# A change to a kernel

A Trainium2 kernel in raw Bass for eight cores. Each change is traced through the code before it is run; then its result is given, and at the end why.

## The inputs

From the reference program:

~~~python
D_MODEL = 1024
BATCH = 8
SEQ = 2048
DEPTH = 1
HEAD_DIM = 64
ATTN_GROUPS = ((128, 1), (512, 4), (2048, 16))
HEADS_PER_GROUP = 8
N_HEADS = HEADS_PER_GROUP * len(ATTN_GROUPS)
ATTN_WIDTH = N_HEADS * HEAD_DIM
ATTN_OUT = HEADS_PER_GROUP * HEAD_DIM
POOL_WINDOWS = (2, 4, 8, 16)
POOL_WIDTH = D_MODEL // 2
POOL_GROUP = POOL_WIDTH // len(POOL_WINDOWS)
D_FF = ((8 * D_MODEL // 3 + 255) // 256) * 256
ROPE_THETA = 10000.0
RMS_EPS = 1e-6
Q_BLOCK = 64
NEG_INF = -1e30
IN_SPLITS = (POOL_WIDTH, ATTN_WIDTH, ATTN_WIDTH, ATTN_WIDTH, D_MODEL, D_MODEL)
IN_WIDTH = sum(IN_SPLITS)
kernel_name = "hybrid_pool_dilated_attn_gated_encoder"
def setup_inputs(seed: int = 0) -> dict:
    key = jax.random.key(seed)
    ks = jax.random.split(key, 16)
    f32 = jnp.float32
    def w(k, shape, fan_in):
        return jax.random.normal(k, shape, f32) * (fan_in ** -0.5)
    def gain(k):
        return 1.0 + 0.05 * jax.random.normal(k, (DEPTH, D_MODEL), f32)
    return {
        "x": jax.random.normal(ks[0], (BATCH, SEQ, D_MODEL), f32),
        "norm_mix_pre": gain(ks[1]),
        "w_in": w(ks[2], (DEPTH, D_MODEL, IN_WIDTH), D_MODEL),
        "w_pool_grp": w(ks[3], (DEPTH, len(POOL_WINDOWS), POOL_GROUP, POOL_GROUP), POOL_GROUP),
        "pool_scale": 1.0 + 0.1 * jax.random.normal(ks[4], (DEPTH, POOL_WIDTH), f32),
        "w_pool_br": w(ks[5], (DEPTH, POOL_WIDTH, D_MODEL), POOL_WIDTH),
        "w_attn_br": w(ks[6], (DEPTH, ATTN_OUT, D_MODEL), ATTN_OUT),
        "w_out": w(ks[7], (DEPTH, D_MODEL, D_MODEL), D_MODEL),
        "norm_mix_post": gain(ks[8]),
        "norm_ffn_pre": gain(ks[9]),
        "w_ffn_gate": w(ks[10], (DEPTH, D_MODEL, D_FF), D_MODEL),
        "w_ffn_up": w(ks[11], (DEPTH, D_MODEL, D_FF), D_MODEL),
        "w_ffn_down": w(ks[12], (DEPTH, D_FF, D_MODEL), D_FF),
        "norm_ffn_post": gain(ks[13]),
    }
~~~

## The kernel

This version passes the check below. Parts that the changes do not touch are left out, as marked.

~~~python
import numpy as np
from contextlib import ExitStack
import concourse.bass as bass
import concourse.mybir as mybir
from concourse.bass_utils import run_bass_kernel_spmd
F32 = mybir.dt.float32
BF16 = mybir.dt.bfloat16
ALU = mybir.AluOpType
AF = mybir.ActivationFunctionType
S = 2048
D = 1024
NT = 16
# ... lines 13 to 17 left out
ARENA_WORDS = 52900
_CACHE = {}
class Tracker:
# ... lines 21 to 26 left out
        self.seen = {e: {} for e in self.q}
# ... lines 28 to 35 left out
    def _deps(self, reads, writes):
        deps = []
        for r in reads:
            t = self.lastw.get(r)
            if t:
                deps.append(t)
        for w in writes:
            t = self.lastw.get(w)
            if t:
                deps.append(t)
            deps.extend(self.readers.get(w, {}).items())
        return deps
    def _waits(self, eng, deps):
        need = {}
        for (s, v) in deps:
            if eng == "pe" and s == "pe":
                continue
            if s == "pe" and v > self.cnt["pe"]:
                raise AssertionError("wait on a future PE mark")
            if self.seen[eng].get(s, 0) < v:
                need[s] = max(need.get(s, 0), v)
        for s, v in need.items():
            self.seen[eng][s] = v
            sem = self.sem[s]
            self.log.append((eng, "wait", s, v))
            self.q[eng].append(lambda e, sem=sem, v=v: e.wait_ge(sem, v))
# ... lines 62 to 68 left out
    def op(self, eng, fn, reads=(), writes=(), mark=True):
        psr = tuple(r for r in reads if isinstance(r, tuple) and r[0] == "ps")
        if psr:
            writes = tuple(writes) + psr
        self._waits(eng, self._deps(reads, writes))
        if mark:
            self.cnt[eng] += 1
            sem = self.sem[eng]
            self.q[eng].append(lambda e, fn=fn, sem=sem: fn(e).then_inc(sem, 1))
            tok = (eng, self.cnt[eng])
        else:
            self.q[eng].append(lambda e, fn=fn: fn(e))
            tok = (eng, self.cnt[eng] + 1)
        self.log.append((eng, "op", tok, mark))
        self._record(tok, reads, writes)
    def dma(self, qeng, key, fn, reads=(), writes=()):
        if key not in self.sem:
            self._mk(key)
        self._waits(qeng, self._deps(reads, writes))
# ... lines 88 to 95 left out
    def inherit(self, new, old):
        got = {}
        for o in old:
            t = self.lastw.get(o)
            for s, v in ([t] if t else []) + list(self.readers.get(o, {}).items()):
                got[s] = max(got.get(s, 0), v)
        for n in new:
            d = self.readers.setdefault(n, {})
            for s, v in got.items():
                d[s] = max(d.get(s, 0), v)
    def barrier(self):
        deps = [(s, c) for s, c in self.cnt.items() if c > 0]
        for eng in self.q:
            self._waits(eng, deps)
def build_program(dbg=None, stop_after=99):
    nc = bass.Bass("TRN2", target_bir_lowering=False)
    def din(name, shape):
        return nc.dram_tensor(name, list(shape), F32, kind="ExternalInput").ap()
    x = din("x", (S, D))
    w_u = din("w_u", (128, 4096))
    w_qk = din("w_qk", (24, 128, 1024))
    w_v = din("w_v", (6, 128, 2048))
    w_gt = din("w_gt", (16, 128, 1024))
    w_pgrp = din("w_pgrp", (512, 128))
    pscale = din("pscale", (128, 4))
    w_pbr = din("w_pbr", (512, D))
    w_abr = din("w_abr", (512, D))
    w_out = din("w_out", (D, D))
    gains = din("gains", (4, D))
# ... lines 125 to 131 stand in the diff
    dbg_out = {}
    if dbg:
        for name, shape in dbg.items():
            dbg_out[name] = nc.dram_tensor("dbg_" + name, list(shape), F32, kind="ExternalOutput").ap()
    with ExitStack() as es:
        arena = es.enter_context(nc.sbuf_tensor("arena", [128, ARENA_WORDS], F32))
        ps = es.enter_context(nc.psum_tensor("ps", [128, 4096], F32))
        tk = Tracker(nc, es)
        _CACHE['tk'] = tk
        def f32v(off, n):
            return arena[:, off:off + n]
        def bfv(off, nwords):
            return arena[:, off:off + nwords].bitcast(BF16)
        def bank(k, n=1):
            return ps[:, k * 512:(k + n) * 512]
        def MM(out, lhsT, rhs, start=True, stop=True, reads=(), writes=(), mark=False, shared=False):
            if shared:
                tk.op("pe", lambda e: e.matmul(out, lhsT=lhsT, rhs=rhs, start=start, stop=stop, skip_group_check=True),
                      reads, writes, mark)
            else:
                tk.op("pe", lambda e: e.matmul(out, lhsT=lhsT, rhs=rhs, start=start, stop=stop), reads, writes, mark)
        def TR(out, in_, reads=(), writes=(), mark=False):
            tk.op("pe", lambda e: e.transpose(out, in_, ident), reads, writes, mark)
        def ACT(out, in_, func, reads=(), writes=(), scale=None, accum_out=None):
            kw = {}
            if scale is not None:
                kw["scale"] = scale
            if accum_out is not None:
                kw["accum_out"] = accum_out
            tk.op("act", lambda e: e.activation(out=out, in_=in_, func=func, **kw), reads, writes)
        def TT(out, in0, in1, op, reads=(), writes=(), eng="dve"):
            tk.op(eng, lambda e: e.tensor_tensor(out=out, in0=in0, in1=in1, op=op), reads, writes)
        def STT(out, in0, scalar, in1, op0, op1, reads=(), writes=()):
# ... lines 165 to 172 left out
        def VCOPY(out, in_, reads=(), writes=()):
            tk.op("dve", lambda e: e.tensor_copy(out=out, in_=in_), reads, writes)
        def RCP(out, in_, reads=(), writes=()):
            tk.op("dve", lambda e: e.reciprocal(out=out, in_=in_), reads, writes)
        def MEMSET(out, val, reads=(), writes=()):
            tk.op("dve", lambda e: e.memset(out, val), reads, writes)
        def DMA(qeng, key, out, in_, reads=(), writes=()):
            tk.dma(qeng, key, lambda e: e.dma_start(out=out, in_=in_), reads, writes)
        dump_n = [0]
        def DUMP(name, src, res):
            if name in dbg_out:
                tk.barrier()
                dst = dbg_out[name]
                DMA("pool", "c0", dst, src, reads=res, writes=("dbg" + name,))
                tk.barrier()
        O_HT = 0
        O_C1 = 8192
        O_SM = 13312
        A = 13824
        hT = bfv(O_HT, 8192).rearrange("p (c t) -> p c t", c=8)
# ... lines 193 to 197 left out
        O_V = A + 4096
        O_QK = A + 16384
        O_WR = A + 28672
        O_WV = A + 32768
        O_CS = A + 34816
        oattnT = bfv(A, 4096).rearrange("p (j t) -> p j t", j=4)
        mixedT = bfv(O_CS, 4096).rearrange("p (g t) -> p g t", g=4)
        stat_i = [0]
        epsb = stat[:, 120:121]
        MEMSET(epsb, EPS, writes=("epsb",))
        st1 = stat[:, 56:104].rearrange("p (k i) -> p k i", k=3)
        MEMSET(st1[:, 0, :], 0.0, writes=tuple(("st1", i) for i in range(NT)))
# ... lines 210 to 223 left out
        band = bfv(O_C1 + 4608, 320).rearrange("p (g x) -> p g x", g=4)
        icnt = f32v(O_SM + 128, 64).rearrange("p (g v t) -> p g v t", g=4, v=2)
        wgrp = [bfv(o_, 64) for o_ in (O_C1 + 4928, O_C1 + 4992, O_C1 + 5056, O_SM + 192)]
        DMA("sp", "c0", f32v(O_SM, 128), c_pk[:, 0:128], writes=("smbf",))
# ... lines 228 to 236 stand in the diff
                DMA("sp", "c1", psc, pscale, writes=("psc",))
                DMA("sp", "c1", f32v(O_SM + 128, 64), c_icnt.partition_broadcast(128), writes=("C1i",))
                tk.retoken("c1", ("C1b", "psc", "C1i"))
        wring = [bfv(O_WR + i * 512, 512).rearrange("p (c f) -> p c f", c=8) for i in range(8)]
        Wv = [bfv(O_WV + i * 1024, 1024).rearrange("p (c f) -> p c f", c=8) for i in range(2)]
        units = [(jp, g) for jp in range(4) for g in range(3)]
        def issue_qk(u):
            jp, g = units[u]
            fc = g * 4 + jp
            for m in range(2):
                s_ = (u % 4) * 2 + m
                DMA("pool", "w%d" % s_, wring[s_].rearrange("p c f -> p (c f)"), w_qk[m * 12 + fc], writes=(("wr", s_),))
        def issue_v(w):
            DMA("pool", "v%d" % (w % 2), Wv[w % 2].rearrange("p c f -> p (c f)"), w_v[w], writes=(("Wv", w % 2),))
        xring = [f32v(O_V + 6144 + i * 1024, 1024) for i in range(6)]
# ... lines 252 to 259 stand in the diff
            sl = i % 6
            r = ("st1", i)
            ACT(hbf[i % 3], xring[sl], AF.Square, reads=(("xr", sl), r), writes=(("hbf", i % 3), r), accum_out=st1[:, 0, i:i + 1])
            tk.op("act", lambda e: e.activation(out=st1[:, 1, i:i + 1], in_=st1[:, 0, i:i + 1], func=AF.Ln, bias=epsb, scale=1.0 / D),
                  (r, "epsb"), (r,))
            ACT(st1[:, 2, i:i + 1], st1[:, 1, i:i + 1], AF.Exp, reads=(r,), writes=(r,), scale=-0.5)
        def p1_s2(i):
            sl = i % 6
            STT(hbf[i % 3], xring[sl], st1[:, 2, i:i + 1], g0, ALU.mult, ALU.mult, reads=(("xr", sl), ("st1", i), "g0"),
                writes=(("hbf", i % 3),))
        def p1_s3(i):
# ... lines 271 to 273 left out
            for c in range(8):
                TR(pb[:, c, :], hb[:, c * 128:(c + 1) * 128], reads=(("hbf", i % 3), "smbf"), writes=(("ps", k),),
                   mark=(c == 7))
        def p1_s4(i):
            k = i % 2
            pb = bank(k).bitcast(BF16).rearrange("p (c t) -> p c t", c=8)
            VCOPY(hT[:, :, i * 128:(i + 1) * 128], pb, reads=(("ps", k),), writes=(("hT", i),))
# ... lines 281 to 283 left out
        def p1_iter(t):
            for stg in reversed(range(4)):
                if 0 <= t - stg < NT:
                    P1[stg](t - stg)
            if t + 5 < NT:
                p1_s1(t + 5)
        HT_ALL = tuple(("hT", i) for i in range(NT))
        DUMP("hT", hT[:, 0, :], HT_ALL)
        def _rest():
# ... lines 293 to 296 left out
            cosT = [f32v(O_CS + q_ * 1024, 512) for q_ in range(4)]
            sinT = [f32v(O_CS + q_ * 1024 + 512, 512) for q_ in range(4)]
            Wu = bfv(O_WV, 2048).rearrange("p (c f) -> p c f", c=8)
            Wpb = bfv(O_WV, 2048).rearrange("p (g d) -> p g d", g=4)
            u2 = [bfv(O_V + 6144 + i * 1024, 1024).rearrange("p (i f) -> p i f", i=NT) for i in range(2)]
            gT = [bfv(o_, 1024) for o_ in (O_V + 8192, O_QK + 2048)]
            QT = [bfv(O_QK + s_ * 3072, 1024) for s_ in range(4)]
            KT = [[bfv(O_QK + s_ * 3072 + 1024 + h_ * 1024, 1024) for h_ in range(2)] for s_ in range(4)]
            Vf = [bfv(O_V + s_ * 3072, 3072) for s_ in range(4)]
# ... lines 306 to 311 stand in the diff
                    tk.op("pool", lambda e, o_=KT[s_][h_][z, :]: e.memset(o_, 0.0), (), (("Kz", s_), "pms"))
            xr_old = tuple(("xr", i) for i in range(6))
            pbanks = [[2, 3, 4, 5, 6, 7]]
            pb_i = [0]
# ... lines 316 to 318 left out
            def issue_gates(dc):
                for i_ in range(2):
                    s_ = (2 * dc + i_) % 8
                    DMA("pool", "w%d" % s_, gring[s_].rearrange("p c f -> p (c f)"),
                        w_gt[i_ * 8 + dc], writes=(("wr", s_),))
            clock = [0.0]
            held = []
            def later(lag, fn, tag=None):
                held.append((clock[0] + lag, fn, tag))
                held.sort(key=lambda h_: h_[0])
# ... lines 329 to 331 left out
            def flush_R(lag=0.0):
                flush_held(clock[0])
                while pendR and pendR[0][5] + lag <= clock[0]:
                    k, q_, outs, res, _, _ = pendR.pop(0)
                    MM(bank(k), rotR, qs[q_], start=False, stop=True, reads=(("qs", q_), "smbf"), writes=(("ps", k),),
# ... lines 337 to 345 stand in the diff
                while any(p_[0] == k for p_ in pendR):
                    clock[0] = max(clock[0], pendR[0][5])
                    flush_R()
                return k
            def qk_step(u, m, tb, after=None):
                jp, g = units[u]
                slot = u % 4
                buf = QT[slot] if m == 0 else KT[slot]
                k = pbank()
                s_ = slot * 2 + m
                for c in range(8):
                    MM(bank(k), wring[s_][:, c, :], hT[:, c, tb * 512:(tb + 1) * 512], start=(c == 0), stop=(c == 7),
                       reads=(("wr", s_),) + HT_ALL[4 * tb:4 * tb + 4], writes=(("ps", k),), mark=(c == 7))
                    if c < 7:
                        yield 1.0
                q_ = qs_i[0] % 3
                qs_i[0] += 1
                tsl = slice(tb * 512, (tb + 1) * 512)
                TT(qs[q_], bank(k), sinT[tb], ALU.mult, reads=(("ps", k), ("cs", tb)), writes=(("qs", q_),))
                TT(bank(k), bank(k), cosT[tb], ALU.mult, reads=(("cs", tb),), writes=(("ps", k),))
                outs = []
                for h_ in range(2) if m == 1 else (None,):
                    pr = slice(0, 128) if h_ is None else slice(64 * h_, 64 * h_ + 64)
                    b_ = buf if h_ is None else buf[h_]
                    if m == 1 and g == 0:
                        outs.append((b_[pr, tsl], bank(k)[pr, :]))
                    elif m == 1 and g == 1:
                        outs.append((b_[pr, :].rearrange("p (c l) -> p c l", c=4)[:, :, tb * 128:(tb + 1) * 128],
                                     bank(k)[pr, :].rearrange("p (l c) -> p c l", c=4)))
                    else:
                        outs.append((b_[pr, :].rearrange("p (c b a) -> p c b a", c=4, b=4)[:, :, :, tb * 32:(tb + 1) * 32],
                                     bank(k)[pr, :].rearrange("p (a b c) -> p c b a", b=4, c=4)))
                made[("u", u)] = made.get(("u", u), 0) + 1
                pendR.append((k, q_, outs, ("QK", slot, m, tb), None, clock[0]))
                if m == 1 and tb == 3:
                    if u + 4 < 12:
                        issue_qk(u + 4)
                    else:
                        issue_gates(u - 8)
                yield 1.0
            def v_step(w, n2):
                half, g = divmod(w, 3)
                s_ = w % 4
                k = pbank()
                for n in (2 * n2, 2 * n2 + 1):
                    for c in range(8):
# ... lines 392 to 401 left out
                        MM(bank(k)[:, (n % 2) * 256:(n % 2 + 1) * 256], lh, Wv[w % 2][:, c, :], start=(c == 0),
                           stop=(c == 7), reads=(("Wv", w % 2),) + hr, writes=(("ps", k),),
                           mark=(c == 7 and n % 2 == 1), shared=True)
                        if c < 7 or n % 2 == 0:
                            yield 0.5
                ACT(Vf[s_].rearrange("p (q a x) -> p q a x", a=3, x=64)[:, n2 * 4:n2 * 4 + 4, 0:3:2, :],
                    bank(k).rearrange("p (q a x) -> p q a x", a=2, x=64), AF.Copy, reads=(("ps", k), ("Vone", s_)),
                    writes=(("V", s_, n2),))
# ... lines 410 to 412 left out
                if w == 5 and n2 == 7:
                    tk.inherit(("Wu",), (("Wv", 0), ("Wv", 1)))
                    DMA("pool", "w6", Wu.rearrange("p c f -> p (c f)"), w_u, writes=("Wu",))
                yield 0.5
# ... lines 417 to 427 left out
            def run(units_, source):
                goal = clock[0] + units_
                while clock[0] < goal:
# ... lines 431 to 435 left out
                    d_ = next(cur[0], None)
                    if d_ is None:
                        cur[0] = None
                        continue
# ... lines 440 to 461 stand in the diff
                yield 0.25
# ... lines 463 to 469 stand in the diff
                    i = 4 * tb + j
                    parts = [(0, 0, 128, 0)]
                    if i == 0:
                        parts = [(0, 0, 8, 128), (0, 8, 128, 8)]
                    if i == NT - 1:
                        parts = [(0, 120, 128, 136), (0, 0, 120, 0)]
                    if i > 0:
                        parts.append((-1, 0, 8, 144))
                    if i < NT - 1:
# ... lines 479 to 485 stand in the diff
                a0, a1 = (8 if tb == 0 else 0), (504 if tb == 3 else 512)
                tk.op("act", lambda e, o_=gT[g % 2][:, tb * 512 + a0:tb * 512 + a1], i_=bank(k)[:, a0:a1], m_=inv:
                      e.mul(out=o_, in_=i_, mul=m_), (("ps", k),), (("grp", g % 2, tb),))
                for v, c0 in ((0, 0),) if tb == 0 else (((1, 504),) if tb == 3 else ()):
                    TT(gT[g % 2][:, tb * 512 + c0:tb * 512 + c0 + 8], bank(k)[:, c0:c0 + 8], icnt[:, g, v, :], ALU.mult,
                       reads=(("ps", k), "C1i"), writes=(("grpE", g % 2, tb),))
                yield 0.1
            def grp_step(g, tb):
                if g == 0 and tb == 0:
                    assert all(j_[1] >= 1000 for j_ in todo)
                    flush_R(-1000.0)
                    tk.inherit(tuple(("mixT", g_, q_) for g_ in range(4) for q_ in range(4)), tuple(("cs", q_) for q_ in range(4)))
                k = pbank()
                MM(bank(k), wgrp[g], gT[g % 2][:, tb * 512:(tb + 1) * 512],
                   reads=(("grp", g % 2, tb), ("grpE", g % 2, tb), "wgrp"), writes=(("ps", k),), mark=True)
                TS(mixedT[:, g, tb * 512:(tb + 1) * 512], bank(k), psc[:, g:g + 1], None, ALU.mult,
                   reads=(("ps", k), "psc"), writes=(("mixT", g, tb),))
                yield 1.0
            issue_v(0)
            vones(0)
# ... lines 506 to 511 stand in the diff
                           [(4 * (n_ % 4) + 8, 1, n_, f_) for n_, f_ in enumerate(u_steps(0))])
            def pro(t):
                return ready.pop(0)[3] if ready and ready[0][0] <= t else None
            for t in range(NT + 4):
# ... lines 516 to 532 stand in the diff
            tk.inherit(tuple(("Vone", s_) for s_ in (2, 3)), xr_old)
            vones(2)
            vones(3)
            tk.inherit(tuple(("oat", j, hh) for j in range(4) for hh in range(2)),
                       tuple(("hbf", i) for i in range(3)) + ("g0",))
# ... lines 538 to 542 left out
            for jp in range(4):
                for hh in range(2):
                    for g in range(3):
                        gt = 4 if g == 2 else 2
                        for b in range(NT // gt):
# ... lines 548 to 550 left out
            pt_i = [0]
            live = {}
            def emit_S(i):
                jp, hh, g, tl = groups[i]
                slot = (jp * 3 + g) % 4
# ... lines 556 to 562 stand in the diff
                Qv = QT[slot].rearrange("p (c b a) -> p c b a", c=4, b=4)
                for m, n in enumerate(tl):
                    o_ = bank(k)[:, m * W:(m + 1) * W]
                    if g == 0:
                        a0 = qwin(0, n)
                        r_ = Qv[:, :, :, a0:a0 + 16]
                        o_ = o_.rearrange("p (c b a) -> p c b a", c=4, b=4)
                    elif g == 1:
                        a0 = qwin(1, n)
                        r_ = Qv[:, n // 4, :, a0:a0 + 64]
                        o_ = o_.rearrange("p (b a) -> p b a", b=4)
                    else:
                        r_ = Qv[:, n // 4, n % 4, :]
                    MM(o_, KT[slot][hh][:, n * 128:(n + 1) * 128], r_, reads=qk + (("Kz", slot),), writes=(("ps", k),), mark=(m == len(tl) - 1))
# ... lines 577 to 583 left out
                else:
                    nt = NT if g == 0 else 4
# ... lines 586 to 589 left out
            def emit_norm(jp, hh, c):
# ... lines 591 to 594 left out
                while any(h_[2] == d_ for h_ in held):
# ... lines 596 to 600 left out
            def emit_PV(i):
                jp, hh, g, tl = groups[i]
                w = (jp // 2) * 3 + g
                s_ = w % 4
# ... lines 605 to 610 left out
                W = 512 // len(tl)
                for m, n in enumerate(tl):
# ... lines 613 to 621 left out
                    elif g == 1:
                        a0 = qwin(1, n)
                        c = n // 4
                        MM(bank(c).rearrange("p (b a) -> p b a", b=4)[:, :, a0:a0 + 64], lh,
                           PT[p_][:, m * W:(m + 1) * W].rearrange("p (b a) -> p b a", b=4),
                           start=False, stop=False, reads=rd, writes=(("ps", c),), mark=lastm, shared=True)
                    else:
                        c = n // 4
                        MM(bank(c)[:, (n % 4) * 128:(n % 4 + 1) * 128], lh, PT[p_][:, m * W:(m + 1) * W],
                           start=False, stop=lastm, reads=rd, writes=(("ps", c),), mark=lastm, shared=True)
# ... lines 632 to 634 left out
            def add(steps, rel, due):
                for n_, s_ in enumerate(steps):
                    jobs.append([rel, due, len(jobs), s_, 8.0])
# ... lines 638 to 654 left out
            NSG = 8
            sg = [f32v(O_QK + 3072 + i * 512, 512) for i in range(NSG)]
            raw = set()
            gseq = [(dc, tb, i_) for dc in range(8) for tb in range(4) for i_ in range(2)]
            g_done = [0]
            def gslot(n):
                return n if n < NSG else (n - NSG) % 8
            def g_step(n, act):
# ... lines 663 to 671 stand in the diff
                       reads=(("wr", s_),) + HT_ALL[4 * tb:4 * tb + 4], writes=(("ps", k),), mark=(c == 7))
                    if c < 7:
                        yield 1.0
                if not act:
                    raw.add(n)
                ACT(sg[gslot(n)], bank(k), AF.Sigmoid if act else AF.Copy, reads=(("ps", k),), writes=(("sg", gslot(n)),))
                g_done[0] = n + 1
                yield 1.0
            def addp(rel, due, fn, units_):
                jobs.append([rel, due, len(jobs), fn, units_])
            def pj(fn, *a):
                return lambda: fn(*a)
            for q in range(4):
                addp(100, 1000, pj(u_step, 0, q), 8.0)
            for tb in range(4):
                addp(104, 1000, pj(band_step, 0, tb), 2.0)
                addp(104, 1000, pj(u_step, 1, tb), 8.0)
# ... lines 689 to 701 stand in the diff
                return 1.5 if i >= 14 and i % 20 in (17, 18, 19, 0) else 0.875
            def pace(i):
                if i < 14:
                    return 18.4
# ... lines 706 to 708 left out
                for r in [r_ for r_ in rels if r_ > i] + [NG]:
                    best = min(best, sum(j_[4] for j_ in todo if j_[0] < r) / sum(wt(q_) for q_ in range(i, r)))
                return max(best * wt(i), 2.0)
            Wab = bfv(O_QK, 2048).rearrange("p (j d) -> p j d", j=4)
# ... lines 713 to 718 left out
            for i in range(NG + 1):
# ... lines 720 to 726 left out
                    clock[0] = goal + 10.0
                    flush_R()
                if i + 1 < NG and (len(sbanks) == 1 or i + 1 not in live):
                    emit_S(i + 1)
# ... lines 731 to 737 stand in the diff
            yield
            msumT = bfv(O_V, 8192).rearrange("p (c t) -> p c t", c=8)
# ... lines 740 to 749 stand in the diff
            for j in range(3):
                DMA("sp", "c1", f32v(O_C1 + j * 1024, 1024), gains[j + 1:j + 2, :].partition_broadcast(128), writes=(("C1g", j),))
            tk.retoken("c1", tuple(("C1g", j) for j in range(3)))
            pbanks[0] = [4, 5, 6, 7]
            ab_i = [0]
            fring = [bfv(o_, 512).rearrange("p (c f) -> p c f", c=8)
                     for o_ in [A + 25600 + i * 512 for i in range(6)] + [A + 18432, A + 18944]]
            def issue_ffn(f):
                for i_, wsrc in enumerate((w_fg, w_fu)):
                    s_ = (2 * f + i_) % 8
                    DMA("pool", "f%d" % s_, fring[s_].rearrange("p c f -> p (c f)"), wsrc[f], writes=(("fr", s_),))
# ... lines 761 to 764 left out
            while g_done[0] < 7:
                for _ in g_step(g_done[0], False):
                    pass
            for idx in range(32):
                dc, tb = divmod(idx, 4)
                if tb == 0:
                    if dc == 0:
                        tk.inherit(("Wout",), v_old)
                        DMA("pool", "w10", Wout, w_out.rearrange("(c p) d -> p c d", p=128), writes=("Wout",))
# ... lines 774 to 782 stand in the diff
                while g_done[0] < min(2 * idx + 2 + LOOK, 64):
                    for _ in g_step(g_done[0], True):
                        pass
                kA, kB = [2 * (ab_i[0] % 2), 2 * (ab_i[0] % 2) + 1]
                ab_i[0] += 1
                for g in range(4):
                    MM(bank(kA), Wpb[:, g, dc * 128:(dc + 1) * 128], mixedT[:, g, tsl], start=(g == 0), stop=(g == 3),
                       reads=("Wpb", ("mixT", g, tb)), writes=(("ps", kA),), mark=(g == 3))
                for j in range(4):
                    oj = oattnT[:, j, :].rearrange("p (c b a) -> p c b a", c=4, b=4)[:, :, :, tb * 32:(tb + 1) * 32]
                    MM(bank(kB), Wab[:, j, dc * 128:(dc + 1) * 128], oj, start=(j == 0),
                       stop=(j == 3), reads=("Wab", ("oat", j, 0), ("oat", j, 1)), writes=(("ps", kB),),
                       mark=(j == 3))
                for o_, kk in ((0, kA), (1, kB)):
                    n = 2 * idx + o_
                    s_ = gslot(n)
                    t_ = n % 4
                    if n in raw:
                        ACT(sg[s_], sg[s_], AF.Sigmoid, reads=(("sg", s_),), writes=(("sg", s_),))
                    if o_ == 0:
                        TT(tt_[t_], bank(kk), sg[s_], ALU.mult, reads=(("ps", kk), ("sg", s_)), writes=(("tt", t_),))
                    else:
                        abc = lambda v_: v_.rearrange("p (a b c) -> p a b c", b=4, c=4)
                        TT(abc(tt_[t_]), bank(kk).rearrange("p (c b a) -> p a b c", c=4, b=4), abc(sg[s_]), ALU.mult,
                           reads=(("ps", kk), ("sg", s_)), writes=(("tt", t_),))
                TT(msumT[:, dc, tsl], tt_[(2 * idx) % 4], tt_[(2 * idx + 1) % 4], ALU.add,
                   reads=(("tt", (2 * idx) % 4), ("tt", (2 * idx + 1) % 4)), writes=(("ms", dc, tb),))
            DUMP("msumT", msumT[:, 0, :], tuple(("ms", 0, tb) for tb in range(4)))
            yield
# ... lines 812 to 819 left out
            h2T = hT
            op_old = tuple(("wr", i) for i in range(8)) + ("Wpb",) + tuple(("mixT", g, tb) for g in range(4) for tb in range(4))
            tk.inherit(tuple(("xr", i) for i in range(3)) + tuple(("tA", i) for i in range(2)) +
# ... lines 823 to 825 left out
            hid = [bfv(o_, 1024) for o_ in hid_off]
            sring = [f32v(O_C1 + 3072 + i * 512, 512) for i in range(4)]
            Wd = bfv(A + 4096, 11264).rearrange("p (f d) -> p f d", f=NF)
            tk.inherit(tuple(("hid", f, tb) for f in range(4) for tb in range(4)),
                       tuple(("oat", j, hh) for j in range(4) for hh in range(2)))
            tk.inherit(tuple(("hid", f, tb) for f in range(4, 12) for tb in range(4)),
                       ("Wab",) + tuple(("sg", i) for i in range(NSG)) + tuple(("tt", i) for i in range(4)))
            tk.inherit(tuple(("sr", i) for i in range(4)), ("C1m", "C1b", "wgrp") + tuple(("PT", i) for i in range(6)))
# ... lines 834 to 840 stand in the diff
                           start=(c == 0), stop=(c == 7), reads=(("ms", c, i // 4), "Wout"),
                           writes=(("ps", kb + half),), mark=(c == 7))
                ta = i % 2
                pres = (("ps", kb), ("ps", kb + 1))
                rs, rr = rstd_act(bank(kb, 2), pres, tileA[ta], (("tA", ta),))
                p4[i] = dict(rs=rs, rr=rr, kb=kb, ta=ta, tb=i % 3, sl=sl)
            def p4_x(i):
                DMA("sp", "x%d" % (i % 3), xring2[i % 3], x[i * 128:(i + 1) * 128, :], writes=(("xr", i % 3),))
            def p4_s2(i):
                d_ = p4[i]
                kb, ta, tb_, sl = d_["kb"], d_["ta"], d_["tb"], d_["sl"]
                pres = (("ps", kb), ("ps", kb + 1))
                STT(tileA[ta], bank(kb, 2), d_["rs"], g1, ALU.mult, ALU.mult, reads=pres + (d_["rr"], ("C1g", 0)),
                    writes=(("tA", ta),))
                TT(tileB[tb_], tileA[ta], xring2[sl], ALU.add, reads=(("tA", ta), ("xr", sl)), writes=(("tB", tb_),))
                DMA("sp", "ys%d" % (i % 3), y[i * 128:(i + 1) * 128, :], tileB[tb_], reads=(("tB", tb_),),
                    writes=(("y", i),))
                if i + 3 < NT:
                    p4_x(i + 3)
            def p4_s3(i):
                d_ = p4[i]
                tb_ = d_["tb"]
                d_["rs2"], d_["rr2"] = rstd_act(tileB[tb_], (("tB", tb_),), hbf2[i % 3], (("hbf", i % 3),))
            def p4_s4(i):
                d_ = p4[i]
                tb_ = d_["tb"]
                STT(hbf2[i % 3], tileB[tb_], d_["rs2"], g2, ALU.mult, ALU.mult, reads=(("tB", tb_), d_["rr2"], ("C1g", 1)),
                    writes=(("hbf", i % 3),))
            def p4_s5(i):
# ... lines 870 to 872 left out
                for c in range(8):
                    TR(pb[:, c, :], hb[:, c * 128:(c + 1) * 128], reads=(("hbf", i % 3), "smbf"), writes=(("ps", k),),
                       mark=(c == 7))
            def p4_s6(i):
# ... lines 877 to 879 left out
                ACT(h2T[:, :, i * 128:(i + 1) * 128], pb, AF.Copy, reads=(("ps", k),), writes=(("hT", i),))
# ... lines 881 to 887 left out
            def ffn(f, tb, early_=False):
                tsl = slice(tb * 512, (tb + 1) * 512)
                kA, kB = fbank(), fbank()
                for kk, i_ in ((kA, 0), (kB, 1)):
                    s_ = (2 * f + i_) % 8
                    for c in range(8):
                        MM(bank(kk), fring[s_][:, c, :], h2T[:, c, tsl], start=(c == 0), stop=(c == 7),
                           reads=(("fr", s_),) + HT_ALL[4 * tb:4 * tb + 4], writes=(("ps", kk),), mark=(c == 7))
                s0 = sr_i[0] % 4
                sr_i[0] += 1
                if early_:
# ... lines 899 to 901 left out
                    def fin():
# ... lines 903 to 907 left out
                    return fin
                ACT(sring[s0], bank(kA), AF.Silu, reads=(("ps", kA),), writes=(("sr", s0),))
                TT(hid[f][:, tsl], bank(kB), sring[s0], ALU.mult, reads=(("ps", kB), ("sr", s0)), writes=(("hid", f, tb),))
            for i in range(3):
                p4_x(i)
# ... lines 913 to 924 stand in the diff
                if t == NT + 1:
                    fbanks[0] = [2, 3, 0, 1, 6, 7]
                    fb_i[0] = 0
                if early and t >= 9 + 4 * early[0][1]:
                    fin[0] = ffn(*early.pop(0), True)
            if fin[0]:
                fin[0]()
            DUMP("h2T", h2T[:, 0, :], HT_ALL)
            yield
            tk.inherit(tuple(("Wdp", f) for f in range(4, 15)), ("Wout",) + tuple(("ms", dc, tb) for dc in range(8) for tb in range(4)))
            tk.inherit(tuple(("hid", f, tb) for f in range(12, NF) for tb in range(4)),
                       tuple(("xr", i) for i in range(3)) + tuple(("tA", i) for i in range(2)) +
# ... lines 937 to 944 left out
            for f in range(4, NF):
                if f < 15:
                    q_ = 2 * (f - 4)
                    DMA("pool", "wd", Wd[:, q_:q_ + 2, :], wd_src[:, q_:q_ + 2, :], writes=(("Wdp", f),))
# ... lines 949 to 954 left out
            yield
            xring3 = [f32v(O_HT + i * 1024, 1024) for i in range(4)]
            tile3 = [f32v(O_HT + 4096 + i * 1024, 1024) for i in range(4)]
            tk.inherit(tuple(("xr3", i) for i in range(4)) + tuple(("tile", i, q_) for i in range(4) for q_ in range(2)), HT_ALL)
            p5 = {}
            def p5_x(i):
                DMA("sp", "z%d" % (i % 4), xring3[i % 4], y[i * 128:(i + 1) * 128, :], reads=(("y", i),),
                    writes=(("xr3", i % 4),))
            HF = (slice(0, 512), slice(512, 1024))
            def p5_s1(i):
                kb = (i % 4) * 2
                t_, o_ = (2 * i) % 4, (2 * i + 1) % 4
# ... lines 967 to 976 left out
                    ACT(tile3[o_][:, HF[half]], bank(kb + half), AF.Square, reads=(("ps", kb + half), rst[half]),
                        writes=(("tile", o_, half), rst[half]), accum_out=st[:, half:half + 1])
                    if half == 0:
                        TS(st[:, 2:3], st[:, 0:1], 1.0 / D, EPS, ALU.mult, ALU.add, reads=(rst[0],), writes=(rst[2],))
                    TT(tile3[t_][:, HF[half]], bank(kb + half), g3[:, HF[half]], ALU.mult, reads=(("ps", kb + half), ("C1g", 2)),
                       writes=(("tile", t_, half),))
# ... lines 983 to 986 left out
            def p5_s2(i):
                d_ = p5.pop(i)
                t_, o_ = d_["t_"], d_["o_"]
# ... lines 990 to 995 left out
                    DMA("sp", "ys%d" % ((i + hs[0]) % 2), y[i * 128:(i + 1) * 128, h_], tile3[o_][:, h_], reads=ro,
                        writes=(("y", i, h_.start),))
# ... lines 998 to 1001 left out
            for t in range(NT + 1):
                if t >= 1:
                    p5_s2(t - 1)
                if t < NT:
                    p5_s1(t)
            yield
# ... lines 1008 to 1034 left out
        def _(e):
            for f_ in tk.q["sp"]:
                f_(e)
    return nc
def _constants():
    f32 = np.float32
    pos = np.arange(S, dtype=f32)
    pw = (10000.0 ** (np.arange(0, 64, 2, dtype=np.float64) / 64.0)).astype(f32)
    inv_freq = (f32(1.0) / pw).astype(f32)
    ang = (pos[:, None] * inv_freq[None, :]).astype(f32)
    cos = np.cos(ang).astype(f32)
# ... lines 1046 to 1052 stand in the diff
        if m % 64 < 32:
            rot[m + 32, m] = -1.0
        else:
            rot[m - 32, m] = 1.0
    i_ = np.arange(128)[:, None]
    c_ = np.arange(128)[None, :]
    band = np.zeros((128, 4, 160), f32)
    icnt = np.zeros((4, 2, 8), f32)
    for g, r in enumerate(POOL_R):
        diag = []
        for i in (0, 1, NT - 1):
            T = 128 * i + np.arange(128)
            cnt = (np.minimum(T + r + 1, S) - np.maximum(T - r, 0)).astype(f32)
            diag.append((np.abs(i_ - c_) <= r).astype(f32) - np.diag(cnt))
            if i == 0:
                icnt[g, 0, :] = 1.0 / cnt[0:8]
            if i == NT - 1:
# ... lines 1070 to 1073 left out
        band[:, g, 144:152] = (np.abs(i_ - 128 - c_) <= r)[:, 0:8]
        band[:, g, 152:160] = (np.abs(i_ + 128 - c_) <= r)[:, 120:128]
    ii = np.arange(128)[:, None, None, None]
    a16 = np.arange(16)[None, None, None, :]
    b4 = np.arange(4)[None, None, :, None]
    c4 = np.arange(4)[None, :, None, None]
    def m0(off):
        return (np.abs(ii - (16 * (a16 + off) + 4 * b4 + c4)) <= 64).astype(f32).reshape(128, 256)
    def m1(off):
        a64 = np.arange(64)[None, None, :]
        return (np.abs(ii[:, 0] - (4 * (a64 + off) + b4[:, 0].reshape(1, 4, 1))) <= 64).astype(f32).reshape(128, 256)
    m2 = (np.abs(i_ - c_) <= 64).astype(f32)
    c_mask = np.concatenate([m0(0), m0(-4), m0(-4), m0(-8), m1(0), m1(-16), m1(-16), m1(-32), m2, m2, m2, m2], axis=1)
    bits = np.concatenate([rot, ident, band.reshape(128, -1), c_mask], axis=1).astype(f32).view(np.uint32) >> 16
    c_pk = (bits[:, 0::2] | (bits[:, 1::2] << 16)).astype(np.uint32).view(f32)
    return dict(c_cs=c_cs, c_pk=c_pk, c_icnt=icnt.reshape(1, -1))
# ... lines 1090 to 1093 left out
def make_in_maps(inputs, n_cores=8):
# ... lines 1095 to 1100 left out
    shared = dict(
# ... lines 1102 to 1117 left out
    shared = {k_: f(v_) for k_, v_ in shared.items()}
# ... lines 1119 to 1125 left out
def kernel(**inputs):
    nc = _get_nc()
    in_maps = make_in_maps(inputs, 8)
    res = run_bass_kernel_spmd(nc, in_maps, core_ids=list(range(8)))
    out = np.stack([np.asarray(r["y"], dtype=np.float32) for r in res.results], axis=0)
    return out
~~~

## The check

Each version is built for the chip and then run in the instruction-level simulator with its race detector on. The run must end, and the outputs must be finite and agree with the reference within bounds. A version can fail by a data race, a semaphore race, a deadlock, NaN or inf, wrong values, a read of memory that it has not written, or a refusal by the build. The simulator fills memory that was never written with NaN and refuses most reads of bytes that still belong to an earlier tile. The race detector takes semaphore waits and drains, with what follows from them, as order. Queue order serves between TensorE's matmuls and transposes, except in the row-tile case below; on another engine it does not order a compute instruction's write after an earlier compute instruction's read, whatever the distance. It also counts as data races, when nothing orders them, two engines on one PSUM bank and 32-partition quadrant, reads included; two matmuls from different row tiles of one tiling mode into one bank and quadrant; and two Pool instructions in which different Q7 cores both read or both write the same 16 partitions, the cores being counted from each operand's start partition. A wait on an engine's compute instruction covers its earlier compute instructions. Most reads of SBUF or PSUM bytes last written under another tensor's name are refused, padding included.

## Change 1, to the kernel above

~~~diff
--- before.py
+++ after.py
@@ -125,7 +125,7 @@
     w_fg = din("w_fg", (NF, 128, 1024))
     w_fu = din("w_fu", (NF, 128, 1024))
     w_fd = din("w_fd", (DFF, D))
-    c_cs = din("c_cs", (128, 4096))
+    c_cs = din("c_cs", (32, 4096))
     c_pk = din("c_pk", (128, 1728))
     c_icnt = din("c_icnt", (1, 64))
     y = nc.dram_tensor("y", [S, D], F32, kind="ExternalOutput").ap()
@@ -228,9 +228,8 @@
         def after_x(i):
             if i == 0:
                 DMA("sp", "c2", g0, gains[0:1, :].partition_broadcast(128), writes=("g0",))
-            if i in (4, 7, 10, 13):
-                q_ = (i - 4) // 3
-                DMA("sp", "c4%d" % q_, f32v(O_CS + q_ * 1024, 1024), c_cs[:, q_ * 1024:(q_ + 1) * 1024], writes=(("cs", q_),))
+            if i == 3:
+                DMA("sp", "c4", arena[0:32, O_CS:O_CS + 4096], c_cs, writes=tuple(("cs", q_) for q_ in range(4)))
             if i == 15:
                 DMA("sp", "c5", f32v(O_C1, 1280), c_pk[:, 448:1728], writes=("C1m",))
                 DMA("sp", "c1", f32v(O_C1 + 4608, 320), c_pk[:, 128:448], writes=("C1b",))
@@ -252,8 +251,8 @@
         hbf = [bfv(A + i * 512, 512) for i in range(3)]
         def p1_s1(i):
             sl = i % 6
-            if i >= 2:
-                tk._waits("sp", tk._deps((("xr", (i - 2) % 6),), ()))
+            if i >= 3:
+                tk._waits("sp", tk._deps((("xr", (i - 3) % 6),), ()))
             DMA("sp", "x%d" % sl, xring[sl], x[i * 128:(i + 1) * 128, :], writes=(("xr", sl),))
             after_x(i)
         def p1_s1b(i):
@@ -306,6 +305,8 @@
             Vn = [v_.rearrange("p (n j x) -> p n j x", n=NT, j=2) for v_ in Vf]
             def vones(s_):
                 tk.op("pool", lambda e, o_=Vn[s_][:, :, :, 64:128]: e.memset(o_, 1.0), (), (("Vone", s_), "pms"))
+            def qk_res(s_):
+                return tuple(("QK", s_, m, tb) for m in range(3) for tb in range(4))
             def kzero(s_):
                 for h_ in range(2):
                     z = slice(64 - 64 * h_, 128 - 64 * h_)
@@ -337,9 +338,9 @@
                        mark=True, shared=True)
                     for n_, (dst, src) in enumerate(outs):
                         if n_ == 1 and made.get(("u", 1), 0):
-                            VCOPY(dst, src, reads=(("ps", k), ("Kz", res[1])), writes=(res,))
+                            VCOPY(dst, src, reads=(("ps", k), ("Kz", res[1])), writes=(("QK", res[1], 2, res[3]),))
                         else:
-                            ACT(dst, src, AF.Copy, reads=(("ps", k), ("Kz", res[1])), writes=(res,))
+                            ACT(dst, src, AF.Copy, reads=(("ps", k), ("Kz", res[1])), writes=(("QK", res[1], res[2] + n_, res[3]),))
             def pbank():
                 k = pbanks[0][pb_i[0] % len(pbanks[0])]
                 pb_i[0] += 1
@@ -440,22 +441,27 @@
                     clock[0] += d_
                     flush_R(RLAG)
                 return True
-            def u_step(g, q):
+            def u_step(g, q, mid=lambda: ()):
                 if g == 0 and q == 0:
-                    tk.inherit(tuple(("u", b_, q_) for b_ in range(2) for q_ in range(4)) +
+                    tk.inherit(tuple(("u", b_, q_) for b_ in range(2) for q_ in range(8)) +
                                tuple((n_, 0, q_) for n_ in ("grp", "grpE") for q_ in range(4)),
                                tuple(("V", 2, n2) for n2 in range(8)) + (("Vone", 2),))
-                k = pbank()
-                for j in range(4):
-                    i = 4 * q + j
-                    for c in range(8):
-                        MM(bank(k)[:, j * 128:(j + 1) * 128], hT[:, c, i * 128:(i + 1) * 128], Wu[:, c, g * 128:(g + 1) * 128],
-                           start=(c == 0), stop=(c == 7), reads=("Wu", ("hT", i)), writes=(("ps", k),),
-                           mark=(c == 7 and j == 3), shared=True)
-                        if c < 7 or j < 3:
-                            yield 0.25
-                VCOPY(u2[g % 2][:, 4 * q:4 * q + 4, :], bank(k).rearrange("p (i f) -> p i f", i=4), reads=(("ps", k),),
-                      writes=(("u", g % 2, q),))
+                for h_ in range(2):
+                    k = pbank()
+                    for j in range(2):
+                        i = 4 * q + 2 * h_ + j
+                        for c in range(8):
+                            MM(bank(k)[:, j * 128:(j + 1) * 128], hT[:, c, i * 128:(i + 1) * 128],
+                               Wu[:, c, g * 128:(g + 1) * 128], start=(c == 0), stop=(c == 7), reads=("Wu", ("hT", i)),
+                               writes=(("ps", k),), mark=(c == 7 and j == 1), shared=True)
+                            if c < 7 or j < 1:
+                                yield 0.25
+                    i = 4 * q + 2 * h_
+                    VCOPY(u2[g % 2][:, i:i + 2, :], bank(k)[:, 0:256].rearrange("p (i f) -> p i f", i=2), reads=(("ps", k),),
+                          writes=(("u", g % 2, 2 * q + h_),))
+                    if h_ == 0:
+                        yield from mid()
+                        yield 0.25
                 if g == 3 and q == 3:
                     tk.inherit(("Wpb",), ("Wu",))
                     DMA("pool", "w8", Wpb, w_pbr.rearrange("(g c) d -> c g d", c=128), writes=("Wpb",))
@@ -463,7 +469,7 @@
             def band_step(g, tb):
                 if g == 1 and tb == 0:
                     tk.inherit(tuple((n_, 1, q_) for n_ in ("grp", "grpE") for q_ in range(4)),
-                               tuple(("QK", 0, m, q_) for m in range(2) for q_ in range(4)) + (("Kz", 0),))
+                               qk_res(0) + (("Kz", 0),))
                 k = pbank()
                 bg = band[:, g, :]
                 for j in range(4):
@@ -479,7 +485,7 @@
                         parts.append((1, 120, 128, 152))
                     for n_, (e, a, b, o_) in enumerate(parts):
                         MM(bank(k)[:, j * 128 + a:j * 128 + b], u2[g % 2][:, i + e, :], bg[:, o_:o_ + b - a], start=(e == 0),
-                           stop=(n_ == len(parts) - 1), reads=(("u", g % 2, (i + e) // 4), "C1b"), writes=(("ps", k),),
+                           stop=(n_ == len(parts) - 1), reads=(("u", g % 2, (i + e) // 2), "C1b"), writes=(("ps", k),),
                            mark=(j == 3 and n_ == len(parts) - 1), shared=True)
                         yield 0.25 if b - a > 8 else 0.1
                 inv = 1.0 / (2 * POOL_R[g] + 1)
@@ -506,6 +512,11 @@
             kzero(0)
             tk._waits("pool", tk._deps((("xr", 1),), ()))
             issue_qk(0)
+            for q_ in range(4):
+                for n_ in (32, 64):
+                    src = arena[0:n_, O_CS + q_ * 1024:O_CS + (q_ + 1) * 1024]
+                    dst = arena[n_:2 * n_, O_CS + q_ * 1024:O_CS + (q_ + 1) * 1024]
+                    tk.op("pool", lambda e, o_=dst, i_=src: e.tensor_copy(out=o_, in_=i_), (("cs", q_),), (("cs", q_), "pms"))
             vones(1)
             kzero(1)
             ready = sorted([(2 * n2 + 5, 0, n2, f_) for n2, f_ in enumerate(w_steps(0))] +
@@ -516,17 +527,17 @@
                 p1_iter(t)
                 clock[0] += 2.0
                 run(9.0, lambda: pro(t))
-                if t == 10:
+                if t == 15:
+                    tk._waits("pool", tk._deps((("xr", 14 % 6),), ()))
                     issue_v(1)
                     issue_qk(1)
-                if t == 13:
+                    kzero(2)
+                    kzero(3)
+                    issue_qk(2)
                     for g in range(4):
                         DMA("pool", "w7", wgrp[g], w_pgrp[g * 128:(g + 1) * 128, :], writes=(("wgrp", g),))
                     tk.lastw["wgrp"] = ("w7", tk.cnt["w7"])
-                    issue_qk(2)
-                    kzero(2)
                     issue_qk(3)
-                    kzero(3)
             run(1000.0, lambda: pro(100))
             pbanks[0] = [5, 6, 7]
             sbanks = [4]
@@ -556,7 +567,7 @@
                 k = sbanks[sc_i[0] % len(sbanks)]
                 sc_i[0] += 1
                 W = 512 // len(tl)
-                qk = tuple(("QK", slot, m, tb) for m in range(2) for tb in range(4))
+                qk = qk_res(slot)
                 need(("u", jp * 3 + g), i)
                 if any(p_[3] in qk for p_ in pendR):
                     flush_R(-1000.0)
@@ -663,9 +674,9 @@
                 dc, tb, i_ = gseq[n]
                 s_ = (2 * dc + i_) % 8
                 if n == 0:
-                    tk.inherit(tuple(("sg", q_) for q_ in range(6)), tuple(("QK", 1, m, q_) for m in range(2) for q_ in range(4)))
+                    tk.inherit(tuple(("sg", q_) for q_ in range(6)), qk_res(1))
                 if n == 6:
-                    tk.inherit(tuple(("sg", q_) for q_ in (6, 7)), tuple(("QK", 2, m, q_) for m in range(2) for q_ in range(4)))
+                    tk.inherit(tuple(("sg", q_) for q_ in (6, 7)), qk_res(2))
                 k = pbank()
                 for c in range(8):
                     MM(bank(k), gring[s_][:, c, :], hT[:, c, tb * 512:(tb + 1) * 512], start=(c == 0), stop=(c == 7),
@@ -689,13 +700,13 @@
             for g in range(1, 4):
                 for tb in range(4):
                     addp(134, 1000, pj(grp_step, g - 1, tb), 1.0)
-                    addp(134, 1000, pj(band_step, g, tb), 2.0)
                     if g < 3:
-                        addp(134, 1000, pj(u_step, g + 1, tb), 8.0)
+                        addp(134, 1000, pj(u_step, g + 1, tb, pj(band_step, g, tb)), 10.0)
+                    else:
+                        addp(149, 1000, pj(g_step, tb, False), 8.0)
+                        addp(134, 1000, pj(band_step, g, tb), 2.0)
             for tb in range(4):
                 addp(134, 1000, pj(grp_step, 3, tb), 1.0)
-            for n in range(4):
-                addp(149, 1001, pj(g_step, n, False), 8.0)
             todo = sorted(jobs, key=lambda j_: (j_[1], j_[2]))
             rels = sorted(set(j_[0] for j_ in jobs))
             def wt(i):
@@ -731,7 +742,7 @@
                 for q_ in pv_at.get(i, ()):
                     emit_PV(q_)
                 if i == 122:
-                    tk.inherit(("Wab",), tuple(("QK", 0, m, tb) for m in range(2) for tb in range(4)))
+                    tk.inherit(("Wab",), qk_res(0))
                     DMA("pool", "w9", Wab, w_abr.rearrange("(j p) d -> p j d", p=128), writes=("Wab",))
             flush_held(1e9)
             DUMP("oattnT", oattnT[0:64, 0, :], (("oat", 0, 0),))
@@ -740,10 +751,10 @@
             Wout = bfv(O_V + 8192, 4096).rearrange("p (c d) -> p c d", c=8)
             tt_ = [f32v(O_QK + 7168 + i * 512, 512) for i in range(4)]
             v_old = (tuple(("V", s_, n2) for s_ in range(4) for n2 in range(8)) + tuple(("Vone", s_) for s_ in range(4)) +
-                     tuple(("u", b_, q_) for b_ in range(2) for q_ in range(4)) +
+                     tuple(("u", b_, q_) for b_ in range(2) for q_ in range(8)) +
                      tuple((n_, b_, q_) for n_ in ("grp", "grpE") for b_ in range(2) for q_ in range(4)))
             tk.inherit(tuple(("ms", dc, tb) for dc in range(8) for tb in range(4)), v_old)
-            tk.inherit(tuple(("tt", i) for i in range(4)), tuple(("QK", 2, m, tb) for m in range(2) for tb in range(4)))
+            tk.inherit(tuple(("tt", i) for i in range(4)), qk_res(2))
             tk.inherit(tuple(("C1g", j) for j in range(3)),
                        ("C1m",) + tuple(("qs", i) for i in range(3)) + tuple(("den", i) for i in range(2)) +
                        tuple(("PT", i) for i in range(6)))
@@ -774,9 +785,9 @@
                     if dc >= 1 and dc + 3 < 8:
                         issue_gates(dc + 3)
                     if dc == 4:
-                        tk.inherit((("fr", 6), ("fr", 7)), tuple((n_, 1, q_) for n_ in ("grp", "grpE") for q_ in range(4)) + tuple(("QK", 0, m, tb_) for m in range(2) for tb_ in range(4)))
+                        tk.inherit((("fr", 6), ("fr", 7)), tuple((n_, 1, q_) for n_ in ("grp", "grpE") for q_ in range(4)) + qk_res(0))
                         tk.inherit(tuple(("fr", i) for i in range(6)),
-                                   tuple(("QK", 3, m, tb_) for m in range(2) for tb_ in range(4)))
+                                   qk_res(3))
                     if dc >= 4:
                         issue_ffn(dc - 4)
                 tsl = slice(tb * 512, (tb + 1) * 512)
@@ -834,7 +845,7 @@
             p4 = {}
             def p4_s1(i):
                 sl = i % 3
-                kb = (i % 2) * 2
+                kb = (0, 2, 6)[i % 3] if i < 8 else (i % 2) * 2
                 for half in range(2):
                     for c in range(8):
                         MM(bank(kb + half), msumT[:, c, i * 128:(i + 1) * 128], Wout[:, c, half * 512:(half + 1) * 512],
@@ -913,12 +924,15 @@
             early = [(f, tb) for tb in range(4) for f in range(4)]
             fin = [None]
             for t in range(NT + 5):
-                if fin[0]:
+                if fin[0] and t < NT:
                     fin[0]()
                     fin[0] = None
                 for stg, fn in reversed(list(enumerate((p4_s1, p4_s2, p4_s3, p4_s4, p4_s5, p4_s6)))):
                     if 0 <= t - stg < NT:
                         fn(t - stg)
+                if fin[0]:
+                    fin[0]()
+                    fin[0] = None
                 if t == NT:
                     fbanks[0] = [0, 1, 6, 7]
                     fb_i[0] = 0
@@ -1046,7 +1060,7 @@
     sin = np.sin(ang).astype(f32)
     p = np.arange(128)
     j = (p % 64) % 32
-    c_cs = np.stack([cos[:, j].T.reshape(128, 4, 512), sin[:, j].T.reshape(128, 4, 512)], axis=2).reshape(128, 4096).astype(f32)
+    c_cs = np.stack([cos.T.reshape(32, 4, 512), sin.T.reshape(32, 4, 512)], axis=2).reshape(32, 4096).astype(f32)
     ident = np.eye(128, dtype=f32)
     rot = np.zeros((128, 128), f32)
     for m in range(128):
~~~

### Trace

1. The hunks, in order.
- `c_cs` shrinks to (32, 4096).
- `after_x`: four DMAs `c40..c43` become one, key `c4`, into `arena[0:32, O_CS:O_CS+4096]`, writing `("cs",0..3)`.
- `p1_s1`: the sp wait moves from `xr` (i-2) to (i-3).
- `qk_res` names `("QK", s, 0..2, tb)`.
- `flush_R`: the second K half writes key m=2.
- `u_step`: two banks per step, 256 columns each, keys `("u", b, 0..7)`, and a `mid` generator.
- `band_step`: inherit through `qk_res(0)`; reads use `// 2`.
- Eight new Pool `tensor_copy`: partitions 0:32 to 32:64, then 0:64 to 64:128.
- Prologue: weight DMAs and `kzero(2)`, `kzero(3)` move to t == 15.
- `emit_S`, `g_step`, `Wab`, `tt`, `fr`: `qk_res`; `v_old` covers eight `u` keys.
- Jobs: `band_step` runs inside `u_step`; `g_step` 0..3 go among the g=3 bands with due 1000.
- `p4_s1`: `kb` from (0,2,6) for i < 8.
- `fin` runs after the stages for t >= NT.
- `_constants`: 32-row table.

2. Table values. The old row p held frequency `(p % 64) % 32`, which equals p % 32. After the copies, rows 32:64 equal rows 0:32 and rows 64:128 equal rows 0:64, so row p holds p % 32. `cos.T` is (32, 2048) and reshapes to (32,4,512). The layout per q is 512 cos then 512 sin, matching `cosT[q]` and `sinT[q]`. The values agree.

3. Order around the table. The single DMA is issued at `after_x(3)`. The trip that calls `p1_s1(0..4)` is left out; the printed `tk._deps((("xr", 1),), ())` before the copies implies early tiles are already issued there. Copy (q, 32) reads `("cs", q)`, so Pool waits on `c4` at its full count. Copy (q, 64) reads and writes `("cs", q)`; `_waits` skips only pe-on-pe, so Pool waits on its own semaphore. The shared key `"pms"` chains each Pool memset or copy here to the previous one as well. This closes the hazard that the Trainium skill's "GPSIMD Engine Reference" warns of: consecutive Pool instructions are no barrier between Q7 cores. The `TT` readers of `sinT[tb]` wait on the last copy through `("cs", tb)`.

4. Legality of the copies. Operands are SBUF fp32, 1024 elements, start partitions 0, 32 and 64, counts 32 and 64. Input and output start on different partitions on Pool. The same page says core k owns partitions 16k..16k+15 for ordinary compute; the Trainium skill does not say whether the build refuses a shifted `tensor_copy`. The check counts cores from each operand's start partition, so it models such operands. In (q,32) core 0 reads 0:16 and writes 32:48; in (q,64) core 0 writes 64:80 and core 2 reads 32:48. All pairs are semaphore-chained by step 3, including against `kzero(0)` before and `vones(1)` after. The weight DMAs issued from Pool between them touch other bytes. This stays the least certain operand.

5. QK keys. Q: `outs` has one entry, key m=0. K: n_=0 gives m=1 on ACT; n_=1 gives m=2 on either engine. The halves go to `KT[slot][0]` and `KT[slot][1]`, disjoint buffers. Is the removed shared key what kept ACT and DVE apart on bank k? No: `op` adds every `("ps", k)` read to `writes`, so the VCOPY still waits on the ACT read. `any(p_[3] in qk ...)` still matches, since m 0 and 1 belong to `qk_res`. Every printed inherit and `emit_S` uses `qk_res`, so write-after-read on slot reuse covers m=2.

6. `u_step` and `band_step`. For q=0: h=0 writes tiles 0,1 to key 0; h=1 tiles 2,3 to key 1. For q=3: keys 6,7, tiles 12..15. `band_step` tile i+e reads key (i+e)//2, the matching one. Two groups share a bank, j=0 then j=1, each finished before the next `start`, so clearing bits harms no open sum.

7. Ring overwrite of `u2`. In the first jobs `band_step(0,tb)` reads `u2[0]` and `u_step(1,tb)` writes `u2[1]`. In loop g=1, `u_step(2,tb)` writes `u2[0]` while its `mid`, `band_step(1,tb)`, reads `u2[1]`, all written in the first jobs. In g=2, `u_step(3,tb)` writes `u2[1]`, `band_step(2,tb)` reads `u2[0]`, including tile 4tb+4, complete after loop g=1. In g=3 the bands read `u2[1]` after all of `u_step(3)`. `gT[g%2]`: `grp_step(g-1,tb)` reads the other buffer, and `grp_step(g-2,·)` finished in the previous loop. `mid` starts after the h=0 VCOPY, so no bank is open when it calls `pbank()`. Each buffer is read only once filled.

8. `g_step` moved earlier. `run` finishes one generator before taking the next; the job picker is left out. The release stays 149, the same value as before, so slot 1 of QK, which `sg` overlays, and the gate weights are released at the same group. Sorted order puts `g_step(0)` ahead of `band_step(3,0)`; a picker that skips it or stalls on it still yields g steps 0..3 in order. The assertion `j_[1] >= 1000` holds with due 1000. The `inherit` at n == 0 orders the ACT write after the readers of `qk_res(1)`. `Wpb` over `Wu` keeps its inherit at g=3, q=3.

9. Prologue move. `range(NT+4)` includes t=15. Slot 14 % 6 = 2; tile 14 was issued at t=9, tile 15 uses slot 3, so the wait names a DMA already queued on sp and cannot cycle. Before the main loop `ready` holds only `w_steps(0)` and `u_steps(0)`, which use `Wv[0]`, `wring[0:2]` and `Kz` 0, all issued earlier. Units 1..3 start after the loop. `issue_qk(4)` comes from unit 0 into slots 0,1 and waits only on PE reads. The four `w7` DMAs are waited at their total. The sp wait at (i-3) is a throttle; the real reuse of slot `i % 6` is in `dma`'s own deps.

10. `p4_s1` banks. kb: i=0..7 gives 0,2,6,0,2,6,0,2; i=8 gives 0, i=9 gives 2. `p4_s2(i)` runs at t=i+1, before `p4_s1(i+1)` in reversed order, so each bank pair is read before reuse. Bank 6,7 is last filled at i=5 and read at t=6. The first early `ffn` is at t=9, after that. `p4_s5` first runs at t=4; its bank index is left out. The later `fbanks` lists, [0,1,6,7] and [2,3,0,1,6,7], omit 4 and 5. Any overlap in time is serialised by the `ps` keys.

11. `fin` order. Early items: tb0 at t=9..12, tb1 at 13..16, tb2 at 17..20. For t >= 16, `fin` of the ffn from t-1 follows the stages. `p4_s1` no longer runs; at t=16 `p4_s2(15)` reads banks 2,3, while the pending ffn of t=15 predates the switch. `fin` still precedes the next `ffn`, so no bank or `sring` slot is overwritten unread.

12. Weighing. No printed line leaves an access unordered or changes a value. The riskiest new access is the partition-shifting Pool copy; its ordering is closed by `(("cs", q_),), (("cs", q_), "pms")`, and its acceptance by the build is the remaining doubt, ahead of the unseen transpose bank in step 10. The forecast is that the version passes.

Verdict before the run: it passes the check (chance of passing: 66 in 100).

### Result

The version passed the check. It also gave the right result on a Trainium2 chip.

## Why change 1 passed

A near version failed with a data race:

~~~text
RaceCondition: Serialization hazard (Pool instruction with Q7 core 2 writing SBUF partitions 32-47 then Pool instruction with Q7 core 0 writing SBUF partitions 32-47): the earlier instruction is Pool instruction #8 and engine Pool is only synchronized with Pool instructions through #7 when the current instruction issues; two Q7 cores both reading, or both writing, the same 16 SBUF partitions at the same time can corrupt data and hang the Pool engine (seen on trn2 hardware). Make the Pool engine wait for the earlier instruction's completion before it issues the current one.
Earlier instruction:
[cut]
~~~

From that version to this one:

~~~diff
--- before.py
+++ after.py
@@ -517,5 +517,5 @@
                     src = arena[0:n_, O_CS + q_ * 1024:O_CS + (q_ + 1) * 1024]
                     dst = arena[n_:2 * n_, O_CS + q_ * 1024:O_CS + (q_ + 1) * 1024]
-                    tk.op("pool", lambda e, o_=dst, i_=src: e.tensor_copy(out=o_, in_=i_), (("cs", q_),), (("cs", q_),))
+                    tk.op("pool", lambda e, o_=dst, i_=src: e.tensor_copy(out=o_, in_=i_), (("cs", q_),), (("cs", q_), "pms"))
             vones(1)
             kzero(1)
~~~

The weakest place was the eight new Pool copies. Copy (q, 32) writes `arena[32:64]` from its start partition, so the check counts core 0 as writing partitions 32-47. The memsets of `vones(0)` and of `kzero(0)` at `h_ = 1` (`z` = 0:64) write those partitions from core 2, in other columns. The `("cs", q_)` key ties a copy only to DMA `c4` and to its own q. The `"pms"` key in `(("cs", q_), "pms")` makes each copy wait on the Pool semaphore of the previous memset or copy.

Without `"pms"` the near version reports "core 2 writing SBUF partitions 32-47 then ... core 0 writing" them, synchronized through #7 but not #8. The message does not name the pair; likely the last `kzero(0)` memset and the first copy. The same key already chained the memsets in the original kernel.

The deciding rule comes from the message and the check: two cores writing the same 16 partitions need a wait, whatever the bytes. On trn2 this has been seen to corrupt data and hang the engine, as the message says; the near version was not run on a chip.

The trace in hindsight. Steps 3 and 4 decided it: they found the `"pms"` chain and applied it "against `kzero(0)` before", the likely pair in the near version's race. Step 4's fixed map, core k on partitions 16k..16k+15, is false for an operand that does not start at partition 0; its core counts, taken from each operand's start, are right.

Step 9 is false in one clause: `issue_qk(4)` "waits only on PE reads". `_deps` also adds the last writer of `("wr", 0)` and `("wr", 1)`, the DMAs of `issue_qk(0)`; these are already issued, so no harm follows.

The result settles both open doubts: the partition-shifting Pool copy builds and gave right values on the chip, and the `p4_s5` bank raised no race. Step 3 guessed that tile 3 is issued before the copies; steps 7 and 8 rested on the left-out job picker, step 10 on the left-out bank index.

To carry over. When a change adds a Pool instruction whose operand starts at another partition than its Pool neighbours, count the Q7 core from each operand's start and confirm a semaphore wait on the neighbour, even where the two touch different columns and share no data key.
